# A change to a kernel

A Trainium2 kernel in raw Bass. Each change is traced through the code before it is run; then its result is given, and at the end why.

## The inputs

From the reference program:

~~~python
D_MODEL = 2048
BATCH = 1
SEQ = 512
DEPTH = 1
DEC_BATCH = 8
DEC_SEQ = 16
PAST_LEN = 128
CHUNK = 64
SSM_WIDTH = D_MODEL // 2
SSM_GROUP = 16
SSM_GROUPS = SSM_WIDTH // SSM_GROUP
SSM_STATE = 64
HEAD_DIM = 64
N_HEADS = (D_MODEL // 2) // HEAD_DIM
N_KV_HEADS = max(1, N_HEADS // 8)
GQA_GROUP = N_HEADS // N_KV_HEADS
ATTN_WIDTH = N_HEADS * HEAD_DIM
KV_WIDTH = N_KV_HEADS * HEAD_DIM
WINDOW = 128
BAND_CHUNKS = -(-WINDOW // CHUNK)
SCALE = HEAD_DIM ** -0.5
N_BUCKETS = 32
MAX_DISTANCE = 128
EPS = 1e-6
IN_WIDTH = 2 * SSM_WIDTH + 2 * ATTN_WIDTH + 2 * KV_WIDTH + 2 * D_MODEL
SPLITS = (SSM_WIDTH,
          2 * SSM_WIDTH,
          2 * SSM_WIDTH + ATTN_WIDTH,
          2 * SSM_WIDTH + ATTN_WIDTH + KV_WIDTH,
          2 * SSM_WIDTH + ATTN_WIDTH + 2 * KV_WIDTH,
          2 * SSM_WIDTH + 2 * ATTN_WIDTH + 2 * KV_WIDTH,
          2 * SSM_WIDTH + 2 * ATTN_WIDTH + 2 * KV_WIDTH + D_MODEL)
kernel_name = "hybrid_s5_swa_sink_stream_step"
~~~

The reference program's inputs, by name, type and shape:

~~~text
x_prompt: float32 [1, 512, 2048]
x_sample: float32 [8, 16, 2048]
cache_k: float32 [1, 8, 128, 2, 64]
cache_v: float32 [1, 8, 128, 2, 64]
state_ssm_re: float32 [1, 8, 64, 64]
state_ssm_im: float32 [1, 8, 64, 64]
norm_gain: float32 [1, 2048]
w_in: float32 [1, 2048, 8448]
ssm_a_re: float32 [1, 64, 64]
ssm_a_im: float32 [1, 64, 64]
ssm_log_dt: float32 [1, 64]
ssm_b_re: float32 [1, 64, 64, 16]
ssm_b_im: float32 [1, 64, 64, 16]
ssm_c_re: float32 [1, 64, 16, 64]
ssm_c_im: float32 [1, 64, 16, 64]
ssm_d: float32 [1, 1024]
w_glu: float32 [1, 1024, 1024]
b_glu: float32 [1, 1024]
q_gain: float32 [1, 64]
k_gain: float32 [1, 64]
attn_sinks: float32 [1, 16]
rel_bias: float32 [32, 16]
w_out_a: float32 [1, 1024, 2048]
w_out_b: float32 [1, 1024, 2048]
w_o: float32 [1, 2048, 2048]
~~~

## The kernel

This version passes the check below. Parts that the changes do not touch are left out, as marked.

~~~python
from contextlib import ExitStack
import concourse.bass as bass
from concourse import mybir
F32 = mybir.dt.float32
F32R = mybir.dt.float32r
ALU = mybir.AluOpType
ACT = mybir.ActivationFunctionType
AX = mybir.AxisListType
ds = bass.ds
P = 128
D = 2048
KT = D // P
PROMPT, SB, ST = 512, 8, 16
TOK = PROMPT + SB * ST
HALF = TOK // 2
TT = TOK // P
WB = 512
W = 1024
HT = W // P
GROUPS, CH, NS = 64, 16, 64
PAIRS = GROUPS // 2
STEP = 8
NCH = TOK // STEP
PCH = PROMPT // STEP
BLK = 8
HD, QC, BAND, PAD = 64, 64, 192, 128
SKEYS = PAD + ST
KVW = PAD + TOK
SCALE = HD ** -0.5
EPS = 1e-6
# ... lines 31 to 33 left out
U_K, U_V, U_Q, U_Z, U_G, U_GLU, U_OUT, U_WO = 8, 9, 10, 18, 34, 66, 70, 86
TWO_PI = 6.283185307179586
ROUND = 12582912.0
# ... lines 37 to 42 stand in the diff
        self.eng, self.sem, self.base, self.n = eng, sem, 0, 0
    def inc(self, ins):
        ins.then_inc(self.sem, 1)
        self.n += 1
    def wait(self):
        self.eng.wait_ge(self.sem, self.base + self.n)
    def loop(self, i, per):
        self.start = self.base + self.n
        self.base, self.n, self.per = self.start + i * per, 0, per
    def end(self, count):
        assert self.n == self.per, (self.n, self.per)
        self.base, self.n = self.start + self.per * count, 0
def build(nc, xT, gain, wts, cst, onehot, rel_tab, sinks, sinks_s, a_re, a_im, log_dt, b_re, b_im, c_re, c_im,
# ... lines 56 to 61 left out
    q_scr = dram("q_scr", (16, HD, TOK))
    k_scr = dram("k_scr", (2, HD, KVW))
    v_scr = dram("v_scr", (KVW, P))
# ... lines 65 to 72 left out
    def at(name, off, shape, dt=F32):
        return nc.alloc_sbuf_tensor_at(name, shape, dt, offset=SBUF0 + 4 * off)
    X, M, R, T, E, S = 0, 20480, 30720, 43008, 48128, 50688
# ... lines 76 to 92 left out
    powers = at("powers", M, [P, BLK, 2, 2, (STEP + 1) * CH])
    bT = at("bT", M + 4608, [P, BLK, 2, P])
    kk = at("kk", M + 6656, [P, 2, P])
# ... lines 96 to 120 left out
    raw = [at(f"raw{i}", R + 2048 * i, [P, D]) for i in range(2)]
    w_hi = [at(f"w_hi{i}", R + 4096 + 4096 * i, [P, D], F32R) for i in range(2)]
# ... lines 123 to 129 stand in the diff
    bim = at("bim", T + 3328, [P, PAIRS, CH])
    cre = at("cre", T + 3840, [P, PAIRS, CH])
# ... lines 132 to 143 left out
    Eb = [at(f"E{i}", E + 640 * i, [P, TOK]) for i in range(4)]
    Yb = [at(f"Y{t}", E + WB * t, [P, WB]) for t in range(TT)]
    rinv = at("rinv", S, [P, TOK])
# ... lines 147 to 153 stand in the diff
    def small(name, shape):
        nonlocal small_at
# ... lines 156 to 159 left out
    qgc = small("qgc", [P, 1])
    kgc = small("kgc", [P, 1])
# ... lines 162 to 174 left out
    tab = small("tab", [32, 16])
    diag = small("diag", [P, CH])
# ... lines 177 to 183 stand in the diff
        ps = ctx.enter_context(nc.psum_tensor("ps", [P, 8, 512], F32))
        x_loaded = [sem(f"x_loaded{k}") for k in range(KT)]
# ... lines 186 to 188 left out
        w_hi_done, w_split = sem("w_hi_done"), sem("w_split")
# ... lines 190 to 192 left out
        proj_done, half_done, acc_free = sem("proj_done"), sem("half_done"), sem("acc_free")
# ... lines 194 to 200 left out
        mats_ready = sem("mats_ready")
        kk_ready, kk_copied, kk_sum = sem("kk_ready"), sem("kk_copied"), sem("kk_sum")
# ... lines 203 to 211 stand in the diff
        v_ready, v_evac = sem("v_ready"), [sem(f"v_evac{p}") for p in range(2)]
# ... lines 213 to 239 left out
        def halves(t):
            return t.rearrange("p (h n) -> p h n", h=2)
        def tiles(*parts):
            return [t[:, k, :] for t in parts for k in range(t.shape[1])]
        x_tiles = tiles(x_hi), tiles(x_lo)
# ... lines 245 to 268 left out
        def _(spe):
            def load(n, slot):
                spe.dma_start(raw[slot][:], wts[ds(n, 1)].rearrange("a p n -> (a p) n")).then_inc(w_loaded[slot], 16)
# ... lines 272 to 276 left out
            for q in range(4):
                if q < 3:
                    spe.wait_ge(part_split, 2 * q + 1)
                else:
                    spe.wait_ge(w_split, 1)
                spe.dma_start(raw[0][:, quarter(q)], wts[2][:, quarter(q)]).then_inc(part_loaded[8 + q], 16)
            for t, src in ((tab, rel_tab), (hot, onehot)):
                spe.dma_start(t[:], src).then_inc(small_loaded, 16)
            spe.wait_ge(w_split, 2)
# ... lines 286 to 292 stand in the diff
                              log_dt[g2:g2 + 1, :].broadcast_to([64, PAIRS])).then_inc(ssm_loaded, 16)
                spe.dma_start(sk[64 * g2:64 * g2 + 64, :], sinks[g2:g2 + 1, :].broadcast_to([64, 8])).then_inc(ssm_loaded, 16)
            for h in range(8):
                spe.dma_start(skS[16 * h:16 * h + 16, :], sinks_s[h:h + 1, :].broadcast_to([16, 2])).then_inc(ssm_loaded, 16)
            def next_unit(n, p):
                spe.wait_ge(w_split, n - 1)
# ... lines 299 to 373 left out
        def _(pe):
            def k_tile(outs, p, k, k0, nk, act_tiles):
                c = (k0 + k) * P
                hi, lo = act_tiles
# ... lines 378 to 384 left out
            def product(outs, p, k0, nk, act_tiles, before=None):
                for k in range(nk):
                    if before is not None:
# ... lines 388 to 397 stand in the diff
                    last = nc.tensor.matmul(ps[:, bank + h, 0:HALF], weights[:], src[:, h * HALF:(h + 1) * HALF],
                                            start=True, stop=True)
                return last
            def parts_of_unit2(k):
                if k in (0, 4, 8):
                    pe.wait_ge(part_split, 6 + k // 4 + 1)
                if k == 12:
                    pe.wait_ge(w_split, 3)
            for k in range(KT):
                for p in range(2):
# ... lines 408 to 413 left out
                    if k == KT - 1:
                        last.then_inc(proj_done, 1)
# ... lines 416 to 418 left out
            nc.tensor.matmul(ps[0:16, 6, 0:RELW], tab[:], hot[:], start=True, stop=True).then_inc(rel_ready, 1)
# ... lines 420 to 494 stand in the diff
                    pe.wait_ge(v_evac[b % 2], b // 2)
                for j in range(4):
                    for g2 in range(2):
                        for ri in range(2):
                            col = (2 * (j % 2) + ri) * NCH
                            last = nc.tensor.matmul(ps[64 * g2:64 * g2 + 64, 4 + 2 * (b % 2) + j // 2, col:col + NCH],
# ... lines 501 to 510 stand in the diff
                for g in range(8):
                    out = ps[:, 6 + g % 2, (g // 2) * NCH:(g // 2 + 1) * NCH]
# ... lines 513 to 515 left out
            def scores(c, kv):
                pe.wait_ge(qk_loaded, 128 * c + 64 * kv + 64)
# ... lines 518 to 529 left out
            def weigh(bank):
                for keys, pt in ((Vm, PTm), (Vt, PTt)):
                    for par in range(2):
                        last = nc.tensor.matmul(
                            ps[64 * par:64 * par + 64, bank, 0:256].rearrange("p (j q) -> p j q", j=4), keys[:],
                            pt[:].rearrange("k (j a q) -> k j a q", j=4, a=2)[:, :, par, :],
                            start=keys is Vm, stop=keys is Vt)
# ... lines 537 to 552 stand in the diff
                weigh(4)
                turn()
                pe.wait_ge(smp_loaded, 80 * c + 80)
                for kv in range(2):
                    last = nc.tensor.matmul(ps[:, 5, kv * SKEYS:(kv + 1) * SKEYS],
# ... lines 558 to 564 stand in the diff
                for kv in range(2):
# ... lines 566 to 573 left out
                for kv in range(2):
                    for keys, pt in ((Vsm, PTsm), (Vst, PTst)):
                        for par in range(2):
                            last = nc.tensor.matmul(
# ... lines 578 to 580 left out
                                start=keys is Vsm, stop=keys is Vst)
# ... lines 582 to 592 stand in the diff
            glu_unit(U_GLU + 1, 1)
            glu_unit(U_GLU + 2, 0)
# ... lines 595 to 601 stand in the diff
                ready = (lambda k: pe.wait_ge(bra_split, k + 1)) if first else None
                product(acc4(p, 1), p, HT, HT, bra_tiles, ready).then_inc(proj_done, 1)
# ... lines 604 to 608 left out
            def wo_tile(p, k, t):
                hi, lo = mix_tiles[0][k][:, P * t:P * t + P], mix_tiles[1][k][:, P * t:P * t + P]
# ... lines 611 to 616 left out
            def wo_unit(b, kg):
                n = U_WO + 4 * b + kg
# ... lines 619 to 630 stand in the diff
                else:
                    rest = range(4 * kg, 4 * kg + 4)
                for k in rest:
                    if b == 0:
                        pe.wait_ge(mix_split, k + 1)
                    for t in range(TT):
                        if b and k == 0:
                            pe.wait_ge(y_free, TT * (b - 1) + t + 1)
# ... lines 639 to 646 left out
        def _(act):
            def A(out, in_, func, **kw):
                return nc.scalar.activation(out, in_, func, **kw)
            def load(out, src, s):
                act.dma_start(out, src).then_inc(s, 16)
            def hi(n, p, k):
                act.wait_ge(w_loaded[p], 16 * k + 16 * p - 16)
                act.wait_ge(proj_done, n - 1)
                A(w_hi[p][:], raw[p][:], ACT.Copy).then_inc(w_hi_done, 1)
# ... lines 656 to 685 left out
            act.wait_ge(x_split, KT)
            act.wait_ge(x_sq, KT)
            for p in range(2):
                act.wait_ge(proj_done, p + 1)
                A(halves(u_raw[p][:]), acc(p), ACT.Copy).then_inc(acc_free, 1)
            def root(var, count):
# ... lines 692 to 697 stand in the diff
            act.wait_ge(rel_ready, 1)
            A(fsb[:], ps[0:16, 6, 0:RELW], ACT.Copy).then_inc(rel_copied, 1)
            def store_u(n, p, i, split=True):
                if split:
                    hi(n + 2, p, i + 1)
                act.wait_ge(acc_free, n + 1)
                act.dma_start(u_scr[ds(n, 1)].rearrange("a p n -> (a p) n"), Eb[p][:]).then_inc(u_stored[p], 16)
            def kk_evac(i):
# ... lines 706 to 722 stand in the diff
                              kk[:]).then_inc(blk_stored, 16)
            for p in range(2):
                act.wait_ge(u_first, p + 1)
                act.dma_start(u_scr[p], Eb[p][:]).then_inc(u_stored[p], 16)
            hi(4, 0, 2)
            act.wait_ge(ssm_loaded, SSM * 16)
            A(sp["dt"][:], sp["dt"][:], ACT.Exp).then_inc(par_act, 1)
            act.wait_ge(par_dve, 1)
            A(sp["mag"][:], sp["arg"][:], ACT.Exp).then_inc(par_act, 1)
            act.wait_ge(par_dve, 2)
            A(sp["sn"][:], sp["rs"][:], ACT.Sin).then_inc(par_act, 1)
# ... lines 734 to 808 stand in the diff
                if b == 4:
                    gate_z(1, 0)
                act.wait_ge(v_ready, b + 1)
                if b % 2 == 0:
                    A(V_part(b), V_psum(b), ACT.Copy).then_inc(v_evac[0], 1)
# ... lines 814 to 987 left out
        def _(dve):
            v = nc.vector
            st = Steps(dve, dve_step)
            for k in range(KT):
# ... lines 992 to 996 left out
                if k:
                    if k > 1:
                        st.wait()
                    ins = v.tensor_tensor(ssum[:], ssum[:], sq[k % 2][:], ALU.add)
# ... lines 1001 to 1005 left out
            def tt(out, a, b, op):
                st.inc(v.tensor_tensor(out, a, b, op))
            def ts(out, a, c1, c2, o1, o2=None):
                st.inc(v.tensor_scalar(out, a, c1, c2, o1, o2) if o2 is not None else v.tensor_scalar(out, a, c1, None, o1))
            def inverse_root(var, count):
                dve.wait_ge(root_ready, count + 1)
                st.inc(v.reciprocal(sq[0][:], sq[0][:]))
                st.wait()
                dve.wait_ge(var_ready, count + 1)
                tt(sq[1][:], var[:], sq[0][:], ALU.mult)
                st.wait()
                tt(sq[1][:], sq[1][:], sq[0][:], ALU.mult)
                st.wait()
                ts(sq[1][:], sq[1][:], -0.5, 1.5, ALU.mult, ALU.add)
# ... lines 1020 to 1029 stand in the diff
                    return row(t).unsqueeze(2).to_broadcast([P, BLK, CH])
                def bc4(t):
# ... lines 1032 to 1048 left out
                for g2 in range(2):
                    r = slice(64 * g2, 64 * g2 + 64)
# ... lines 1051 to 1056 stand in the diff
                    nxt = power(k + 1)
                    tt(nxt[:, :, :, 0], pt1[:, :, :, 0], pt2[:, :, :, 1], ALU.add)
                    ins = v.tensor_tensor(nxt[:, :, :, 1], pt1[:, :, :, 1], pt2[:, :, :, 0], ALU.subtract)
# ... lines 1060 to 1062 left out
                    else:
                        ins.then_inc(mats_ready, 1)
            def skip_term(i):
                tt(dI[:], diag[:].unsqueeze(1).broadcast_to([P, 2, CH]), dsk[:, 2 * i:2 * i + 2].unsqueeze(2).to_broadcast([P, 2, CH]),
                   ALU.mult)
                dve.wait_ge(kk_copied, i + 1)
                st.wait()
                v.tensor_tensor(kk[:, :, 0:CH], kk[:, :, 0:CH], dI[:], ALU.add).then_inc(kk_sum, 1)
# ... lines 1071 to 1074 left out
            def evac_u(n, p, i):
                dve.wait_ge(proj_done, n + 1)
                dve.wait_ge(u_stored[p], 16 * i)
                scale_u(p, acc(p)).then_inc(acc_free, 1)
# ... lines 1079 to 1145 left out
            ts(nskS[:], skS[:], -1.0, None, ALU.mult)
# ... lines 1147 to 1206 stand in the diff
                tt(rc1[:], src, lr8[:], ALU.mult)
                tt(rc2[:], src, li8[:], ALU.mult)
                st.wait()
                tt(rc1[:], rc1[:], V[:, :, :, ds(c, 1)].rearrange("p j r o -> p j (r o)"), ALU.add)
                st.wait()
                tt(dst, rc1[:], rc2[:, :, ::-1], ALU.add)
# ... lines 1213 to 1221 stand in the diff
                dve.wait_ge(v_ready, b + 1)
                v.tensor_copy(V_part(b), V_psum(b)).then_inc(v_evac[1], 1)
# ... lines 1224 to 1346 left out
                tt(za, za, G_t[m].rearrange("p (s k) -> p s k", s=STEP), ALU.mult)
# ... lines 1348 to 1354 stand in the diff
                for t in BRB_AT[m]:
# ... lines 1356 to 1361 left out
            def mix(i, m, p):
                dve.wait_ge(proj_done, U_OUT + m + 1)
                dve.wait_ge(gate_loaded[p], 32 * i + 32)
# ... lines 1365 to 1371 stand in the diff
                dve.wait_ge(mix_hi_done, t + 1)
# ... lines 1373 to 1385 left out
            for b in range(4):
                for t in range(TT):
                    if t < TT - 1:
                        dve.wait_ge(y_tile, (TT - 1) * b + t + 1)
                    else:
                        dve.wait_ge(proj_done, U_WO + 4 * b + 4)
                    dve.wait_ge(res_loaded[t], 16 * b + 16)
                    v.tensor_tensor(Yb[t][:], ps[:, t, :], Yb[t][:], ALU.add).then_inc(y_free, 1)
def skew(flat, rows, width):
# ... lines 1395 to 1401 stand in the diff
    import concourse.bacc as bacc
# ... lines 1403 to 1409 left out
    w_in = units(a["w_in"][0], KT, 66)
# ... lines 1411 to 1417 stand in the diff
        return np.moveaxis(t, 0, 2).reshape((P, PAIRS) + t.shape[3:])
    cst = np.zeros((3, P, P), np.float32)
    cst[0] = np.eye(P)
    cst[1] = np.kron(np.eye(2), np.ones((HD, HD)))
    cst[2, :, 0:CH] = np.tile(np.eye(CH), (8, 1))
# ... lines 1423 to 1455 left out
    def kv(t):
        t = t.reshape(2, HD, 2 * P)
# ... lines 1458 to 1463 stand in the diff
~~~

## The check

Each version is built for the chip and then run in the instruction-level simulator with its race detector on. The run must end, and the outputs must be finite and agree with the reference within bounds. A version can fail by a data race, a semaphore race, a deadlock, NaN or inf, wrong values, a read of memory that it has not written, or a refusal by the build. The simulator fills memory that was never written with NaN and refuses most reads of bytes that still belong to an earlier tile.

## Change 1, to the kernel above

~~~diff
--- before.py
+++ after.py
@@ -37,6 +37,9 @@
 PI_IN = 3.1415925
 SBUF0 = 16512
 C_AT = (8, 11, 13, 16)
+NTOK = 10
+SSM_BANK = (6, 7, 5, 6)
+KV_BANK = (0, 1, 4, 2, 3)
 BRB_AT = ((), (), (0, 1), (2, 3), (4, 5), (6, 7), (), ())
 class Steps:
     def __init__(self, eng, sem):
@@ -123,7 +126,7 @@
     w_lo = [at(f"w_lo{i}", R + 6144 + 4096 * i, [P, D], F32R) for i in range(2)]
     sq = [at(f"sq{i}", T + 640 * i, [P, TOK]) for i in range(2)]
     ssum = at("ssum", T + 1280, [P, TOK])
-    k_norm = at("k_norm", T + 1280, [P, TOK])
+    k_norm = at("k_norm", T + 640, [P, TOK])
     sp = {n: at(f"sp_{n}", T + 1920 + 32 * i, [P, PAIRS]) for i, n in enumerate(
         "are aim dt arg mag ang t k ks r rc rs sn cs den lr li nr cr ci x1 x2 p2r p2i p4r p4i y1 y2".split())}
     bre = at("bre", T + 2816, [P, PAIRS, CH])
@@ -147,7 +150,6 @@
     Qp = at("Qp", S + 640, [P, 4, QC])
     Hst = at("Hst", S + 1152, [P, 8, NCH])
     ident = at("ident", S + 1792, [P, P])
-    bones = at("bones", S + 1920, [P, P])
     lr8 = at("lr8", S + 2048, [P, PAIRS, 2])
     li8 = at("li8", S + 2112, [P, PAIRS, 2])
     small_at = S + 2176
@@ -177,7 +179,11 @@
     zeros = at("zeros", E + 2056, [P, P])
     fsb = at("fsb", E + 2184, [16, RELW])
     ones = at("ones", E, [P, P])
-    vN = at("vN", E + 1920, [P, 5, P])
+    kvb = at("kvb", E + 1280, [P, TT, 2 * P])
+    q_tok = [at(f"q_tok{i}", (E, T + 2560)[i], [P, TT, WB]) for i in range(2)]
+    sq_tok = [at(f"sq_tok{i}", (T + 1280, M + 9344)[i], [P, WB]) for i in range(2)]
+    hvar, hroot, htmp = [at(n, T + 1792 + 40 * i, [P, 8 * TT]) for i, n in enumerate(("hvar", "hroot", "htmp"))]
+    rt = at("rt", T + 1912, [P, TT])
     with ctx:
         def sem(name):
             return ctx.enter_context(nc.semaphore(name))
@@ -203,9 +209,12 @@
         bt_ready, bt_copied = sem("bt_ready"), sem("bt_copied")
         blk_stored, c_stored = sem("blk_stored"), sem("c_stored")
         u_stored = [sem(f"u_stored{p}") for p in range(2)]
-        sq_done, norm_ready, normed = sem("sq_done"), sem("norm_ready"), sem("normed")
         var_ready, root_ready = sem("var_ready"), sem("root_ready")
-        v_trans, v_copied = sem("v_trans"), sem("v_copied")
+        tok_ready, tok_var, tok_root, tok_scale = sem("tok_ready"), sem("tok_var"), sem("tok_root"), sem("tok_scale")
+        tok_tile, tok_free = sem("tok_tile"), sem("tok_free")
+        sq_done, sq_read, hvar_ready, hroot_ready = sem("sq_done"), sem("sq_read"), sem("hvar_ready"), sem("hroot_ready")
+        k_normed, k_turned, k_copied = sem("k_normed"), sem("k_turned"), sem("k_copied")
+        q_normed, q_turned, q_copied = sem("q_normed"), sem("q_turned"), sem("q_copied")
         k_stored, v_stored, q_stored = sem("k_stored"), sem("v_stored"), [sem(f"q_stored{p}") for p in range(2)]
         pads_stored = sem("pads_stored")
         u_loaded, bst_loaded = sem("u_loaded"), [sem(f"bst_loaded{p}") for p in range(2)]
@@ -286,7 +295,7 @@
             load(3, 1)
             for t, src in ((sp["are"], a_re), (sp["aim"], a_im), (bre, b_re), (bim, b_im), (cre, c_re),
                            (cim, c_im), (dsk, dskip), (bcol, bglu), (qgc, qg), (kgc, kg),
-                           (ident, cst[0]), (bones, cst[1]), (diag, cst[2][:, 0:CH])):
+                           (ident, cst[0]), (diag, cst[2][:, 0:CH])):
                 spe.dma_start(t[:], src).then_inc(ssm_loaded, 16)
             for g2 in range(2):
                 spe.dma_start(sp["dt"][64 * g2:64 * g2 + 64, :],
@@ -388,10 +397,12 @@
                         before(k)
                     last = k_tile(outs, p, k, k0, nk, act_tiles)
                 return last
-            def in_unit(n, p, before=None, whole=True):
+            def in_unit(n, p, before=None, whole=True, free=None):
                 if whole:
                     pe.wait_ge(w_split, n + 1)
-                pe.wait_ge(acc_free, n - 1)
+                if free is None:
+                    free = n - 1
+                pe.wait_ge(acc_free, free)
                 product(acc(p), p, 0, KT, x_tiles, before).then_inc(proj_done, 1)
             def sum_squares(src, bank, weights):
                 for h in range(2):
@@ -420,75 +431,132 @@
             pe.wait_ge(ssum_done, 1)
             pe.wait_ge(prep, 2)
             sum_squares(ssum, 4, ones).then_inc(ss_ready, 1)
+            for t in range(TT):
+                last = nc.tensor.matmul(ps[:, 7, t:t + 1], ssum[:, P * t:P * t + P], ones[:, 0:1], start=True, stop=True)
+            last.then_inc(tok_ready, 1)
             def ssm_mats(i):
                 pe.wait_ge(mats_ready, i + 1)
                 for jj in range(2):
                     for ri in range(2):
                         for q in range(4):
                             j = 4 * jj + q
-                            last = nc.tensor.matmul(ps[32 * q:32 * q + 32, 4, jj * P:(jj + 1) * P],
+                            last = nc.tensor.matmul(ps[32 * q:32 * q + 32, 5, jj * P:(jj + 1) * P],
                                                     bdiag[:, j, ri, :], powers[:, j, 0, ri, 0:P],
                                                     start=(ri == 0), stop=(ri == 1))
                 last.then_inc(kk_ready, 1)
-                for half in range(2):
-                    if half:
+                for part in range(4):
+                    if part == 2:
                         pe.wait_ge(kk_copied, i + 1)
-                    for j in range(4):
+                    if part == 3:
+                        pe.wait_ge(bt_copied, 4 * i + 1)
+                    for j in range(2):
                         for ri in range(2):
-                            s = 2 * j + ri
-                            last = nc.tensor.transpose(ps[:, (6, 4)[half] + s // 4, (s % 4) * P:(s % 4 + 1) * P],
-                                                       powers[:, 4 * half + j, 1, ri, 0:P], ident[:])
+                            last = nc.tensor.transpose(ps[:, SSM_BANK[part], (2 * j + ri) * P:(2 * j + ri + 1) * P],
+                                                       powers[:, 2 * part + j, 1, ri, 0:P], ident[:])
                     last.then_inc(bt_ready, 1)
             in_unit(2, 0, parts_of_unit2, False)
             in_unit(3, 1)
             in_unit(4, 0)
             in_unit(5, 1)
+            in_unit(6, 0)
             pe.wait_ge(ssm_loaded, SSM * 16)
             pe.wait_ge(rel_copied, 1)
             pe.wait_ge(var_ready, 1)
+            pe.wait_ge(tok_var, 1)
             ssm_mats(0)
-            in_unit(6, 0)
             in_unit(7, 1)
-            pe.wait_ge(bt_copied, 2)
-            ssm_mats(1)
-            in_unit(U_K, 0)
-            in_unit(U_V, 1)
-            pe.wait_ge(bt_copied, 4)
-            ssm_mats(2)
-            def k_and_v(k):
+            def tok_product(out, p, k, t, c, width):
+                hi, lo = x_tiles[0][k][:, P * t:P * t + P], x_tiles[1][k][:, P * t:P * t + P]
+                for act, w in ((hi, w_hi), (hi, w_lo), (lo, w_hi)):
+                    last = nc.tensor.matmul(out, act, w[p][:, c:c + width],
+                                            start=(k == 0 and act is hi and w is w_hi),
+                                            stop=(k == KT - 1 and act is lo))
+                return last
+            def kv_tile(k, t):
+                return tok_product(ps[:, KV_BANK[t], 0:2 * P], k // 8, k, t, k % 8 * 2 * P, 2 * P)
+            pe.wait_ge(acc_free, 7)
+            for g in range(2):
+                pe.wait_ge(w_split, U_K + g + 1)
+                if g == 0:
+                    for k in range(6):
+                        for t in range(3):
+                            kv_tile(k, t)
+                    pe.wait_ge(acc_free, 8)
+                    for k in range(6):
+                        for t in range(3, TT):
+                            kv_tile(k, t)
+                for k in range(8 * g if g else 6, 8 * g + 8):
+                    if k == 13:
+                        pe.wait_ge(bt_copied, 4)
+                        ssm_mats(1)
+                    for t in range(TT):
+                        last = kv_tile(k, t)
+                        if k == KT - 1 and t < TT - 1:
+                            last.then_inc(tok_tile, 1)
+                last.then_inc(proj_done, 1)
+            def turn_k():
+                pe.wait_ge(bt_copied, 8)
+                pe.wait_ge(k_normed, 1)
+                for t in range(TT):
+                    last = nc.tensor.transpose(ps[:, 5 + t // 4, (t % 4) * P:(t % 4 + 1) * P], kvb[:, t, 0:P], ident[:])
+                last.then_inc(k_turned, 1)
+            def turn_q(b, first):
+                pe.wait_ge(q_normed, TT * b + TT)
+                pe.wait_ge(q_copied, 4 * b + first)
+                for r in range(2):
+                    for t in range(TT):
+                        i = TT * r + t
+                        last = nc.tensor.transpose(ps[:, 5 + i // 4, (i % 4) * P:(i % 4 + 1) * P],
+                                                   q_tok[b][:, t, P * (first + r):P * (first + r) + P], ident[:])
+                    last.then_inc(q_turned, 1)
+            def q_before(b, k):
+                if b == 0:
+                    if k == 5:
+                        turn_k()
+                    if k == 9:
+                        pe.wait_ge(k_copied, 1)
+                        ssm_mats(2)
+                else:
+                    if k == 5:
+                        pe.wait_ge(bt_copied, 12)
+                        ssm_mats(3)
+                    if k == 10:
+                        pe.wait_ge(bt_copied, 16)
+                        turn_q(0, 0)
+                    if k == 13:
+                        turn_q(0, 2)
+            for b in range(2):
+                for k in range(KT):
+                    n, p = U_Q + 4 * b + k // 4, k // 4 % 2
+                    if k % 4 == 0:
+                        pe.wait_ge(w_split, n + 1)
+                    q_before(b, k)
+                    for i in range(TT):
+                        t = KV_BANK[i] if b == 0 and k == 0 else i
+                        if k == 0:
+                            pe.wait_ge(tok_free, TT * b + i + 1)
+                        last = tok_product(ps[:, t, :], p, k, t, (k % 4) * WB, WB)
+                        if k == KT - 1 and t < TT - 1:
+                            last.then_inc(tok_tile, 1)
+                    if k % 4 == 3:
+                        last.then_inc(proj_done, 1)
+            def last_turns(k):
                 if k == 2:
-                    pe.wait_ge(bt_copied, 6)
-                    pe.wait_ge(sq_done, 1)
-                    sum_squares(Eb[2], 4, bones).then_inc(norm_ready, 1)
-                    pe.wait_ge(acc_free, U_V + 1)
-                    for j in range(5):
-                        last = nc.tensor.transpose(ps[:, 6 + j // 4, (j % 4) * P:(j % 4 + 1) * P],
-                                                   Eb[1][:, j * P:(j + 1) * P], ident[:])
-                    last.then_inc(v_trans, 1)
-            def squares_of(j):
-                def before(k):
-                    if k == 4:
-                        pe.wait_ge(bt_copied, 8)
-                        for p in range(2):
-                            pe.wait_ge(sq_done, j + p + 2)
-                            pe.wait_ge(var_ready, j + p + 1)
-                            sum_squares(Eb[2 + p], 4 + 2 * p, bones).then_inc(norm_ready, 1)
-                return before
-            in_unit(U_Q, 0, k_and_v)
-            in_unit(U_Q + 1, 1)
-            pe.wait_ge(var_ready, 2)
-            pe.wait_ge(v_copied, 2)
-            ssm_mats(3)
-            with pe.Fori(1, 4) as i:
-                in_unit(U_Q + 2 * i, 0, squares_of(2 * i - 2))
-                in_unit(U_Q + 2 * i + 1, 1)
-            in_unit(U_Z, 0, squares_of(6))
-            in_unit(U_Z + 1, 1)
+                    turn_q(1, 0)
+                if k == 6:
+                    turn_q(1, 2)
+            pe.wait_ge(tok_free, 2 * TT + 2)
+            in_unit(U_Z, 0, free=8)
+            pe.wait_ge(tok_free, 2 * TT + 4)
+            in_unit(U_Z + 1, 1, last_turns, free=8)
+            def z_unit(n, p):
+                in_unit(n, p, free=n - 1 - NTOK)
             pe.wait_ge(u_loaded, 16 * 8)
-            pe.wait_ge(normed, 9)
+            pe.wait_ge(q_copied, 8)
+            pe.wait_ge(tok_free, 3 * TT)
             for b in range(8):
                 if b == 4:
-                    in_unit(U_Z + 2, 0)
+                    z_unit(U_Z + 2, 0)
                 if b % 2 == 0:
                     pe.wait_ge(bst_loaded[b // 2 % 2], 16 * (b // 4 + 1))
                 if b >= 2:
@@ -501,10 +569,10 @@
                                                     Bst[b // 2 % 2][:, 4 * (b % 2) + j, ri, 64 * g2:64 * g2 + 64],
                                                     U[:, 2 * (4 * b + j) + g2, :], start=True, stop=True)
                 last.then_inc(v_ready, 1)
-            in_unit(U_Z + 3, 1)
+            z_unit(U_Z + 3, 1)
             with pe.Fori(2, 8) as i:
                 for p in range(2):
-                    in_unit(U_Z + 2 * i + p, p)
+                    z_unit(U_Z + 2 * i + p, p)
             def y_unit(c):
                 pe.wait_ge(y_loaded, 272 * c + 272)
                 pe.wait_ge(h_staged, 64 * c + 64)
@@ -537,16 +605,16 @@
                 last.then_inc(pv_done, 1)
             with pe.Fori(0, 8) as c:
                 n = U_G + 4 * c
-                in_unit(n, 0)
+                z_unit(n, 0)
                 y_unit(c)
                 pe.wait_ge(o_copied, 3 * c + 1)
                 scores(c, 0)
-                in_unit(n + 1, 1)
+                z_unit(n + 1, 1)
                 pe.wait_ge(gelu_done, c + 1)
                 pe.wait_ge(probs, 3 * c + 1)
                 turn()
                 scores(c, 1)
-                in_unit(n + 2, 0)
+                z_unit(n + 2, 0)
                 pe.wait_ge(pt_copied, 3 * c + 1)
                 pe.wait_ge(probs, 3 * c + 2)
                 pe.wait_ge(vb_loaded, 64 * c + 32)
@@ -558,7 +626,7 @@
                                             Qs[:, 8 * kv:8 * kv + 8, :].rearrange("p a q -> p (a q)"),
                                             Ks[:, kv, :], start=True, stop=True)
                 last.then_inc(scored, 1)
-                in_unit(n + 3, 1)
+                z_unit(n + 3, 1)
                 pe.wait_ge(pt_copied, 3 * c + 2)
                 pe.wait_ge(probs, 3 * c + 3)
                 smp = Sb[:].rearrange("p j s -> p (j s)")
@@ -582,11 +650,11 @@
                 last.then_inc(pv_done, 1)
             def glu_unit(n, p, first=False):
                 pe.wait_ge(w_split, n + 1)
-                pe.wait_ge(acc_free, n - 1)
+                pe.wait_ge(acc_free, n - 1 - NTOK)
                 ready = (lambda k: pe.wait_ge(g_split, k + 1)) if first else None
                 product(acc4(p, 0), p, 0, HT, g_tiles, ready).then_inc(half_done, 1)
                 if first:
-                    pe.wait_ge(acc_free, n)
+                    pe.wait_ge(acc_free, n - NTOK)
                 product(acc4(p, 1), p, HT, HT, g_tiles).then_inc(proj_done, 1)
             glu_unit(U_GLU, 0, True)
             pe.wait_ge(o_copied, 25)
@@ -595,7 +663,7 @@
             glu_unit(U_GLU + 3, 1)
             def out_unit(n, p, first=False):
                 pe.wait_ge(w_split, n + 1)
-                pe.wait_ge(acc_free, n - 1)
+                pe.wait_ge(acc_free, n - 1 - NTOK)
                 if first:
                     pe.wait_ge(brb_split, HT)
                 product(acc4(p, 0), p, 0, HT, brb_tiles)
@@ -619,12 +687,12 @@
                 p = kg % 2
                 pe.wait_ge(w_split, n + 1)
                 if b == 0 and kg == 0:
-                    pe.wait_ge(acc_free, U_WO - 1)
+                    pe.wait_ge(acc_free, U_WO - 1 - NTOK)
                     for k in range(2):
                         pe.wait_ge(mix_split, k + 1)
                         for t in range(4):
                             wo_tile(p, k, t)
-                    pe.wait_ge(acc_free, U_WO)
+                    pe.wait_ge(acc_free, U_WO - NTOK)
                     for k in range(2):
                         last = wo_tile(p, k, 4)
                     rest = range(2, 4)
@@ -692,6 +760,8 @@
                 act.wait_ge(var_ready, count + 1)
                 A(sq[0][:], var[:], ACT.Sqrt).then_inc(root_ready, 1)
             root(rinv, 0)
+            act.wait_ge(tok_var, 1)
+            A(rt[:], hvar[:, 0:TT], ACT.Sqrt).then_inc(tok_root, 1)
             act.wait_ge(w_loaded[1], 16)
             act.wait_ge(proj_done, 2)
             A(w_hi[1][:], raw[1][:], ACT.Copy).then_inc(w_hi_done, 1)
@@ -706,17 +776,16 @@
                 if i:
                     act.wait_ge(blk_stored, 32 * i)
                 act.wait_ge(kk_ready, i + 1)
-                A(kk[:], ps[:, 4, 0:2 * P].rearrange("p (j n) -> p j n", j=2), ACT.Copy).then_inc(kk_copied, 1)
+                A(kk[:], ps[:, 5, 0:2 * P].rearrange("p (j n) -> p j n", j=2), ACT.Copy).then_inc(kk_copied, 1)
             def bt_evac(i):
-                for half in range(2):
-                    act.wait_ge(bt_ready, 2 * i + half + 1)
-                    b0 = (6, 4)[half]
-                    dst = bT[:, 4 * half:4 * half + 4].rearrange("p (b j) r n -> p b j r n", b=2)
-                    src = ps[:, b0:b0 + 2, :].rearrange("p b (j r n) -> p b j r n", j=2, r=2)
-                    A(dst[:, :, :, 0], src[:, :, :, 0], ACT.Copy)
-                    A(dst[:, :, :, 1], src[:, :, :, 1], ACT.Copy, scale=-1.0).then_inc(bt_copied, 1)
+                for part in range(4):
+                    act.wait_ge(bt_ready, 4 * i + part + 1)
+                    dst = bT[:, 2 * part:2 * part + 2]
+                    src = ps[:, SSM_BANK[part], :].rearrange("p (j r n) -> p j r n", j=2, r=2)
+                    A(dst[:, :, 0], src[:, :, 0], ACT.Copy)
+                    A(dst[:, :, 1], src[:, :, 1], ACT.Copy, scale=-1.0).then_inc(bt_copied, 1)
             def ssm_store(i):
-                act.wait_ge(bt_copied, 2 * i + 2)
+                act.wait_ge(bt_copied, 4 * i + 4)
                 act.dma_start(b_scr[:, ds(BLK * i, BLK)], bT[:]).then_inc(blk_stored, 16)
                 act.wait_ge(kk_sum, i + 1)
                 act.dma_start(m_scr.rearrange("g c n -> (g c) n").rearrange("(m q) n -> q m n", q=P)[:, 2 * i:2 * i + 2],
@@ -734,75 +803,103 @@
             A(sp["cs"][:], sp["rc"][:], ACT.Sin).then_inc(par_act, 1)
             store_u(2, 0, 1, False)
             store_u(3, 1, 1)
-            for i in range(2, 4):
-                store_u(2 * i, 0, i)
-                store_u(2 * i + 1, 1, i)
-                kk_evac(i - 2)
-                bt_evac(i - 2)
-                ssm_store(i - 2)
-            def square(n, p, i):
-                hi(n + 2, p, i + 1)
-                act.wait_ge(acc_free, n + 1)
-                A(Eb[2 + p][:], Eb[p][:], ACT.Square).then_inc(sq_done, 1)
+            store_u(4, 0, 2)
+            store_u(5, 1, 2)
+            kk_evac(0)
+            bt_evac(0)
+            store_u(6, 0, 3)
+            ssm_store(0)
+            store_u(7, 1, 3)
+            hi(U_Q, 0, U_Q // 2)
+            kk_evac(1)
+            bt_evac(1)
+            ssm_store(1)
+            def tok_evac(blk, n, dst, src):
+                for t in range(TT):
+                    if t < TT - 1:
+                        act.wait_ge(tok_tile, (TT - 1) * blk + t + 1)
+                    else:
+                        act.wait_ge(proj_done, n + 1)
+                    A(dst[:, t, :], src(t), ACT.Copy, scale=rt[:, t:t + 1]).then_inc(tok_free, 1)
             act.wait_ge(pads_stored, 16 * 3)
             act.wait_ge(f_stored, 16)
-            def store_q(i, p):
-                act.wait_ge(normed, 2 * i + p + 2)
-                act.dma_start(q_scr[ds(4 * i + 2 * p, 2)].rearrange("a d n -> (a d) n"), Eb[p][:]).then_inc(q_stored[p], 16)
-            square(U_K, 0, U_K // 2)
-            kk_evac(2)
-            bt_evac(2)
-            hi(U_V + 2, 1, U_V // 2 + 1)
-            ssm_store(2)
-            act.wait_ge(v_trans, 1)
-            A(vN[:].rearrange("p j n -> p (j n)")[:, 0:512], ps[:, 6, :], ACT.Copy).then_inc(v_copied, 1)
-            A(vN[:, 4, :], ps[:, 7, 0:P], ACT.Copy).then_inc(v_copied, 1)
-            act.wait_ge(v_copied, 2)
-            load(v_scr[PAD:KVW, :].rearrange("(j p) n -> p j n", p=P), vN[:], v_stored)
-            load(v_out, Eb[1][:, PROMPT - P:TOK], v_stored)
+            act.wait_ge(tok_scale, 1)
+            tok_evac(0, U_V, kvb, lambda t: ps[:, KV_BANK[t], 0:2 * P])
+            hi(U_Q + 1, 1, U_Q // 2)
+            act.wait_ge(tok_free, TT)
+            A(sq[0][:].rearrange("p (t n) -> p t n", t=TT), kvb[:, :, 0:P], ACT.Square).then_inc(sq_done, 1)
+            load(v_scr[PAD:KVW, :].rearrange("(j p) n -> p j n", p=P), kvb[:, :, P:2 * P], v_stored)
+            load(v_out.rearrange("p (j n) -> p j n", j=2), kvb[:, 3:5, P:2 * P], v_stored)
+            def head_root(i, count):
+                act.wait_ge(hvar_ready, i + 1)
+                A(hroot[:, 0:count], hvar[:, 0:count], ACT.Sqrt).then_inc(hroot_ready, 1)
+            head_root(0, 2 * TT)
             hi(U_Q + 2, 0, U_Q // 2 + 1)
-            root(Eb[2], 1)
-            kk_evac(3)
-            act.wait_ge(normed, 1)
+            act.wait_ge(k_turned, 1)
+            A(k_norm[:], ps[:, 5:7, :].rearrange("p b n -> p (b n)")[:, 0:TOK], ACT.Copy,
+              scale=kgc[:, 0:1]).then_inc(k_copied, 1)
+            act.wait_ge(k_copied, 1)
             for kv in range(2):
                 load(k_scr[kv, 0:HD, PAD:KVW], k_norm[64 * kv:64 * kv + 64, :], k_stored)
             load(k_out, k_norm[:, PROMPT - P:TOK], k_stored)
+            hi(U_Q + 3, 1, U_Q // 2 + 1)
+            kk_evac(2)
+            bt_evac(2)
+            ssm_store(2)
+            hi(U_Q + 4, 0, U_Q // 2 + 2)
+            def q_squares(b):
+                act.wait_ge(tok_free, TT * b + 2 * TT)
+                for t in range(TT):
+                    m = TT * b + t
+                    if m > 1:
+                        act.wait_ge(sq_read, m - 1)
+                    A(sq_tok[m % 2][:], q_tok[b][:, t, :], ACT.Square).then_inc(sq_done, 1)
+            def store_q(b, first):
+                for r in range(2):
+                    j = 4 * b + first + r
+                    act.wait_ge(q_turned, j + 1)
+                    if j >= 2:
+                        act.wait_ge(q_stored[r], 16 * (j // 2))
+                    A(sq[r][:], ps[:, 5:8, :].rearrange("p b n -> p (b n)")[:, TOK * r:TOK * r + TOK], ACT.Copy,
+                      scale=qgc[:, 0:1]).then_inc(q_copied, 1)
+                    act.wait_ge(q_copied, j + 1)
+                    act.dma_start(q_scr[2 * j:2 * j + 2].rearrange("a d n -> (a d) n"), sq[r][:]).then_inc(q_stored[r], 16)
+            for p in range(2):
+                act.wait_ge(u_stored[p], 64)
+            act.wait_ge(v_stored, 32)
+            act.wait_ge(k_stored, 48)
+            tok_evac(1, U_Q + 3, q_tok[0], lambda t: ps[:, t, :])
+            hi(U_Q + 5, 1, U_Q // 2 + 2)
+            q_squares(0)
+            kk_evac(3)
             bt_evac(3)
-            act.wait_ge(v_stored, 32)
-            def square_q(i, p):
-                act.wait_ge(acc_free, U_Q + 2 * i + p + 1)
-                A(Eb[2 + p][:], Eb[p][:], ACT.Square).then_inc(sq_done, 1)
-            for p in range(2):
-                square_q(0, p)
-            hi(U_Q + 3, 1, U_Q // 2 + 1)
+            head_root(1, 8 * TT)
             ssm_store(3)
-            def finish_q(i):
-                root(Eb[2], 2 * i + 2)
-                store_q(i, 0)
-                root(Eb[3], 2 * i + 3)
-                hi(U_Q + 2 * i + 4, 0, U_Q // 2 + i + 2)
-                store_q(i, 1)
-            def squares_q(i):
-                square_q(i, 0)
-                hi(U_Q + 2 * i + 3, 1, U_Q // 2 + i + 1)
-                square_q(i, 1)
-            finish_q(0)
-            squares_q(1)
-            with act.Fori(2, 4) as i:
-                finish_q(i - 1)
-                squares_q(i)
-            finish_q(3)
+            hi(U_Q + 6, 0, U_Q // 2 + 3)
+            hi(U_Q + 7, 1, U_Q // 2 + 3)
+            store_q(0, 0)
+            store_q(0, 2)
+            hi(U_Z, 0, U_Z // 2)
+            act.wait_ge(mats_ready, 4)
+            tok_evac(2, U_Q + 7, q_tok[1], lambda t: ps[:, t, :])
+            hi(U_Z + 1, 1, U_Z // 2)
+            q_squares(1)
+            head_root(2, 8 * TT)
+            hi(U_Z + 2, 0, U_Z // 2 + 1)
+            store_q(1, 0)
+            store_q(1, 2)
             def gate(func, scr, n, idx, p, i, split=True):
                 if split:
                     hi(n + 2, p, i + 1)
-                act.wait_ge(acc_free, n + 1)
+                act.wait_ge(acc_free, n + 1 - NTOK)
                 A(Eb[p][:], Eb[p][:], func).then_inc(gated, 1)
                 act.wait_ge(gated, idx + 1)
                 act.dma_start(scr, Eb[p][:]).then_inc(z_stored[p], 16)
             def gate_z(i, p, split=True):
                 gate(ACT.Silu, z_scr[ds(2 * i + p, 1)].rearrange("a p n -> (a p) n"), U_Z + 2 * i + p, 2 * i + p, p,
                      U_Z // 2 + i, split)
-            act.wait_ge(k_stored, 48)
+            for p in range(2):
+                act.wait_ge(q_stored[p], 64)
             gate_z(0, 0, False)
             gate_z(0, 1)
             for b in range(8):
@@ -1020,10 +1117,21 @@
                 st.wait()
             dve.wait_ge(ss_ready, 1)
             v.tensor_scalar(halves(rinv[:]), ps[:, 4:6, 0:HALF], 1.0 / D, EPS, ALU.mult, ALU.add).then_inc(var_ready, 1)
+            dve.wait_ge(tok_ready, 1)
+            v.tensor_scalar(hvar[:, 0:TT], ps[:, 7, 0:TT], 1.0 / D, EPS, ALU.mult, ALU.add).then_inc(tok_var, 1)
             inverse_root(rinv, 0)
             tt(rinv[:], sq[0][:], sq[1][:], ALU.mult)
             st.wait()
-            def mats(i):
+            def small_root(var, root, tmp):
+                st.inc(v.reciprocal(root, root))
+                st.wait()
+                tt(tmp, var, root, ALU.mult)
+                st.wait()
+                tt(tmp, tmp, root, ALU.mult)
+                st.wait()
+                ts(tmp, tmp, -0.5, 1.5, ALU.mult, ALU.add)
+                st.wait()
+            def mats(i, at={}):
                 def row(t):
                     return t[:, ds(BLK * i, BLK)]
                 def bc(t):
@@ -1051,6 +1159,8 @@
                     for ri in range(2):
                         ts(bdiag[r, :, ri, CH * g2:CH * g2 + CH], p0[r, :, 1, ri], (1.0, -1.0)[ri], None, ALU.mult)
                 for k in range(STEP):
+                    if k in at:
+                        at[k]()
                     tt(flat4(pt1[:]), flat4(power(k)), bc4(s["lr"]), ALU.mult)
                     tt(flat4(pt2[:]), flat4(power(k)), bc4(s["li"]), ALU.mult)
                     st.wait()
@@ -1147,60 +1257,69 @@
             st.inc(v.memset(bdiag[:], 0.0))
             st.wait()
             def block_free(i):
-                dve.wait_ge(bt_ready, 2 * i)
+                dve.wait_ge(bt_ready, 4 * i)
                 dve.wait_ge(c_stored, 64 * i)
+            def tok_rinv():
+                dve.wait_ge(tok_var, 1)
+                dve.wait_ge(tok_root, 1)
+                small_root(hvar[:, 0:TT], rt[:], htmp[:, 0:TT])
+                v.tensor_tensor(rt[:], rt[:], htmp[:, 0:TT], ALU.mult).then_inc(tok_scale, 1)
+            def head_var(count):
+                v.tensor_scalar(hvar[:, 0:count], hvar[:, 0:count], 1.0 / HD, EPS, ALU.mult, ALU.add).then_inc(hvar_ready, 1)
+            def head_norm(i, count):
+                dve.wait_ge(hvar_ready, i + 1)
+                dve.wait_ge(hroot_ready, i + 1)
+                small_root(hvar[:, 0:count], hroot[:, 0:count], htmp[:, 0:count])
+                tt(hroot[:, 0:count], hroot[:, 0:count], htmp[:, 0:count], ALU.mult)
+                st.wait()
+            def k_squares():
+                dve.wait_ge(tok_scale, 1)
+                dve.wait_ge(sq_done, 1)
+                st.inc(v.tensor_reduce(hvar[:, 0:2 * TT], sq[0][:].rearrange("p (h d) -> p h d", d=HD), AX.X, ALU.add))
+                st.wait()
+                head_var(2 * TT)
+            def k_scale():
+                head_norm(0, 2 * TT)
+                k4 = kvb[:, :, 0:P].rearrange("p t (h d) -> p t h d", h=2)
+                r4 = hroot[:, 0:2 * TT].rearrange("p (t h) -> p t h", h=2).unsqueeze(3).broadcast_to([P, TT, 2, HD])
+                v.tensor_tensor(k4, k4, r4, ALU.mult).then_inc(k_normed, 1)
+            def q_norms(b):
+                for t in range(TT):
+                    m = TT * b + t
+                    dve.wait_ge(sq_done, m + 2)
+                    v.tensor_reduce(hvar[:, 8 * t:8 * t + 8], sq_tok[m % 2][:].rearrange("p (h d) -> p h d", d=HD),
+                                    AX.X, ALU.add).then_inc(sq_read, 1)
+                dve.wait_ge(sq_read, TT * b + TT)
+                head_var(8 * TT)
+                head_norm(b + 1, 8 * TT)
+                for t in range(TT):
+                    q3 = q_tok[b][:, t, :].rearrange("p (h d) -> p h d", d=HD)
+                    v.tensor_tensor(q3, q3, hroot[:, 8 * t:8 * t + 8].unsqueeze(2).to_broadcast([P, 8, HD]),
+                                    ALU.mult).then_inc(q_normed, 1)
             evac_u(3, 1, 1)
-            for i in range(2, 4):
-                if i > 2:
-                    block_free(i - 2)
-                mats(i - 2)
-                for p in range(2):
-                    evac_u(2 * i + p, p, i)
-                skip_term(i - 2)
+            mats(0, {4: lambda: evac_u(4, 0, 2)})
+            evac_u(5, 1, 2)
+            tok_rinv()
+            evac_u(6, 0, 3)
+            skip_term(0)
+            block_free(1)
+            mats(1, {4: lambda: evac_u(7, 1, 3)})
+            skip_term(1)
             block_free(2)
-            mats(2)
+            mats(2, {3: k_squares, 6: k_scale})
+            skip_term(2)
+            block_free(3)
+            mats(3)
+            q_norms(0)
+            skip_term(3)
+            q_norms(1)
             def evac(n, p, wait=None):
                 dve.wait_ge(proj_done, n + 1)
                 if wait is not None:
                     wait()
                 v.tensor_tensor(halves(Eb[p][:]), acc(p), halves(rinv[:]), ALU.mult).then_inc(acc_free, 1)
-            def norm_var(count, p):
-                dve.wait_ge(norm_ready, count + 1)
-                v.tensor_scalar(halves(Eb[2 + p][:]), ps[:, 4 + 2 * p:6 + 2 * p, 0:HALF], 1.0 / HD, EPS,
-                                ALU.mult, ALU.add).then_inc(var_ready, 1)
-            def norm(count, p, gcolumn, out):
-                inverse_root(Eb[2 + p], count + 1)
-                tt(sq[0][:], sq[0][:], sq[1][:], ALU.mult)
-                st.wait()
-                v.scalar_tensor_tensor(out=out[:], in0=Eb[p][:], scalar=gcolumn[:, 0:1], in1=sq[0][:],
-                                       op0=ALU.mult, op1=ALU.mult).then_inc(normed, 1)
-            evac(U_K, 0, lambda: dve.wait_ge(u_stored[0], 64))
-            evac(U_V, 1, lambda: dve.wait_ge(u_stored[1], 64))
-            skip_term(2)
-            block_free(3)
-            mats(3)
-            norm_var(0, 0)
-            norm(0, 0, kgc, k_norm)
-            for p in range(2):
-                def free():
-                    dve.wait_ge(normed, 1)
-                    dve.wait_ge(v_stored, 32)
-                evac(U_Q + p, p, free)
-            skip_term(3)
-            for p in range(2):
-                norm_var(p + 1, p)
-                norm(p + 1, p, qgc, Eb[p])
-            with dve.Fori(1, 4) as i:
-                st.loop(i - 1, 10)
-                for p in range(2):
-                    evac(U_Q + 2 * i + p, p, lambda: dve.wait_ge(q_stored[p], 16 * i))
-                for p in range(2):
-                    norm_var(2 * i + p + 1, p)
-                    norm(2 * i + p + 1, p, qgc, Eb[p])
-            st.end(3)
             def z_evac(i, p):
                 def wait():
-                    dve.wait_ge(q_stored[p], 64)
                     dve.wait_ge(z_stored[p], 16 * i)
                 evac(U_Z + 2 * i + p, p, wait)
             def chunk_step(c, src, dst):
@@ -1213,9 +1332,11 @@
                 st.wait()
             def hcol(c):
                 return H[:, :, :, ds(c, 1)].rearrange("p j r o -> p j (r o)")
+            dve.wait_ge(q_turned, 4)
             for p in range(2):
                 z_evac(0, p)
-            dve.wait_ge(k_stored, 48)
+            for p in range(2):
+                dve.wait_ge(q_stored[p], 64)
             for b in range(1, 8, 2):
                 if b == 5:
                     z_evac(1, 0)
@@ -1348,7 +1469,7 @@
             st.wait()
             for m in range(HT):
                 if m % 2:
-                    dve.wait_ge(acc_free, U_GLU + m // 2 + 1)
+                    dve.wait_ge(acc_free, U_GLU + m // 2 + 1 - NTOK)
                 else:
                     dve.wait_ge(glu_sig, m // 2 + 1)
                 v.tensor_tensor(Eb[m % 2][:], Eb[m % 2][:], za_in[:, m, :], ALU.mult).then_inc(bra_done, 1)
@@ -1365,7 +1486,7 @@
                 tt(halves(Eb[2 + p][:]), acc4(p, 0), halves(Eb[2 + p][:]), ALU.mult)
                 v.tensor_tensor(halves(Eb[p][:]), acc4(p, 1), halves(Eb[p][:]), ALU.mult).then_inc(acc_free, 1)
                 st.wait()
-                dve.wait_ge(acc_free, U_OUT + m + 1)
+                dve.wait_ge(acc_free, U_OUT + m + 1 - NTOK)
                 v.tensor_tensor(mixed[:, ds(m, 1), :].rearrange("p a n -> p (a n)"), Eb[p][:], Eb[2 + p][:],
                                 ALU.add).then_inc(mix_done, 1)
             def mix_lo_tile(t):
@@ -1395,7 +1516,7 @@
     span = RELW - 1
     return flat[:, QC - 1:QC - 1 + rows * span].rearrange("h (q w) -> q h w", w=span)[:, :, 0:width]
 SMALL = 2
-SSM = 13 + 4 + 8
+SSM = 12 + 4 + 8
 def kernel(**inputs):
     import math
     import numpy as np
@@ -1411,7 +1532,9 @@
     glu = cols(a["w_glu"][0], HT, HT).reshape(4, 2, P, HT, P).transpose(0, 2, 1, 3, 4).reshape(4, P, D)
     ab = np.stack([cols(a["w_out_b"][0], HT, KT), cols(a["w_out_a"][0], HT, KT)], 2).reshape(KT, P, D)
     w_o = a["w_o"][0].reshape(4, 4, P, 4, WB).transpose(3, 0, 2, 1, 4).reshape(KT, P, D)
-    wts = np.concatenate([w_in[0:8], w_in[24:26], w_in[16:24], w_in[8:16], w_in[26:34], w_in[34:66],
+    w_kv = a["w_in"][0][:, 3072:3328].reshape(2, 8, P, 2 * P).transpose(0, 2, 1, 3).reshape(2, P, D)
+    w_q = a["w_in"][0][:, 2048:3072].reshape(4, 4, P, 2, WB).transpose(3, 0, 2, 1, 4).reshape(8, P, D)
+    wts = np.concatenate([w_in[0:8], w_kv, w_q, w_in[8:16], w_in[26:34], w_in[34:66],
                           glu, ab, w_o], 0)
     def by_state(t):
         t = t.reshape((PAIRS, 2, NS) + t.shape[2:])
@@ -1458,6 +1581,7 @@
         return (t[:, :, :P].transpose(2, 0, 1).reshape(1, 1, P, 2, HD),
                 t[:, :, P:].reshape(2, HD, SB, ST).transpose(2, 3, 0, 1).reshape(1, SB, ST, 2, HD))
     kp, ks = kv(r["out_k_out"])
-    vp, vs = kv(r["out_v_out"])
+    v_tok = r["out_v_out"].reshape(P, 2, 2, HD).transpose(1, 0, 2, 3)
+    vp, vs = v_tok[0].reshape(1, 1, P, 2, HD), v_tok[1].reshape(1, SB, ST, 2, HD)
     res = (y[:PROMPT].reshape(1, PROMPT, D), y[PROMPT:].reshape(SB, ST, D), hp[0], hp[1], kp, vp, hs[0], hs[1], ks, vs)
     return tuple(np.ascontiguousarray(t) for t in res)
~~~

### Trace

1. Hunks in order.
- Constants: `NTOK`, `SSM_BANK`, `KV_BANK`.
- SBUF: `k_norm` moves to T+640, `bones` goes, and `kvb`, `q_tok`, `sq_tok`, `hvar`, `hroot`, `htmp`, `rt` arrive in E, T and M.
- Semaphores: the `norm*` and `v_trans`/`v_copied` names go; the `tok_*`, `k_*`, `q_*`, `hvar_ready`, `hroot_ready` and `sq_read` names come.
- SP: one constant load fewer, `SSM` 12+4+8.
- PE: token sums in bank 7, SSM blocks on banks 5-7, token-major K/V and Q on banks 0-4, turns through banks 5-7, `acc_free` counts less 10.
- ACT: new evacuation, squares, roots and stores.
- DVE: small roots, head norms, reordered `mats`.
- Host: `w_kv`, `w_q`, `v_tok` layouts.

2. SBUF spans. `hvar`, `hroot`, `htmp` end at T+1912 and `rt` at T+1917, below `sp` at T+1920. They lie inside `ssum`. Could PE still read `ssum` when `hvar` is written? DVE first waits `tok_ready`, which sits on the last matmul that reads `ssum`; PE matmuls complete in order. Closed. `ones` shares E with `Eb[0]`; that same wait precedes `inverse_root` and the scaling of Eb.

3. `kvb` fills E+1280..2560, over `zeros` and `fsb`. ACT waits `pads_stored` 48 and `f_stored` 16 before `tok_evac(0, ...)`. `q_tok[0]` fills E..E+2560; ACT waits `u_stored` 64 twice, `v_stored` 32 and `k_stored` 48, and has passed `k_turned`, so PE's reads of `kvb` are over. `q_tok[1]` at T+2560 covers `bre` and its neighbours; `mats_ready` 4 precedes its writes. `sq_tok[1]` at M+9344 lies over buffers declared on lines which are left out; no claim is made about it.

4. `sq` reuse. ACT squares K into `sq[0]` after `tok_scale`, past DVE's `rinv` work. `k_norm` is now `sq[1]`; `k_stored` 48 precedes `store_q`. Squares: m=0 and 1 need no wait, m=2 waits `sq_read` 1, m=9 waits 8. DVE waits `sq_done` m+2, the K square being the first. These counts agree.

5. `hvar`/`hroot`. Could `head_root(1)` overwrite `hroot` under `k_scale`? `k_normed` goes to PE, then `k_turned` to ACT, ahead of `head_root(1)`. For `head_root(2)`, the path is `q_normed` 5, `q_turned`, `store_q(0, ...)`. Ordered. Each small operation has `st.wait()` or a named semaphore before its result is used.

6. Accumulator banks. K/V begins at `acc_free` 7, freeing banks 0 and 1 from unit 6; bank 4 was read before `var_ready`. Banks 2 and 3 wait 8. Q at b=0, k=0 visits `KV_BANK[i]` after `tok_free` i+1, exactly the bank of evacuation i. At b=1, `tok_free` 6..10 frees banks 0..4. Z starts at `tok_free` 12 and 14, then uses `acc_free` n-11: unit 20 asks 9, the first Z evacuation. The counts meet.

7. SSM banks. `kk` uses 5; parts use 6, 7, 5, 6. Part 2 waits `kk_copied` i+1, part 3 waits `bt_copied` 4i+1, and later blocks wait 4, 8 and 12. `turn_k` waits 8 and writes 5-6; `ssm_mats(2)` waits `k_copied`. No pair is loose here.

8. Progress. PE at Q b=0, k=5 needs `k_normed`. DVE supplies it inside `mats(2)` at steps 3 and 6, after `tok_evac(0)` and `head_root(0)`; ACT's `hi(U_Q + 2, ...)` asks PE for proj_done 11, which k=3 gives. At k=9, `ssm_mats(2)` needs `kk_evac(2)`; ACT reaches it after `hi(U_Q + 3, ...)`, which asks proj_done 12, given at k=7. At b=1, k=5, `ssm_mats(3)` follows `mats(3)`; ACT's `q_squares(0)` is drained by DVE's `q_norms(0)`. `turn_q(0, 0)` at k=10 needs `q_normed` 5 and `bt_copied` 16. Last, `turn_q(1, 2)` needs `q_copied` 6 from `store_q(1, 0)`; `hi(U_Z + 2, ...)` before it needs proj_done 19, unit U_Z, already done. No cycle appears.

9. Values. Token rows are scaled by `rt`, head sums by 1/HD, and gains per partition after the turn. `w_q` reshapes to half b, four k tiles, width 512, matching `(k % 4) * WB`. `kvb[:, 3:5, ...]` gives v rows 384..639, which `v_tok` unpacks. Each 512-column fp32 product fits one bank.

10. Now the Q turns. PE runs
`last = nc.tensor.transpose(ps[:, 5 + i // 4, ...` with `i = TT * r + t`, and `last.then_inc(q_turned, 1)` stands inside the `r` loop.
For r=0, i=0..3 go to bank 5 and i=4 to bank 6, columns 0:128. Then `q_turned` becomes 1. For r=1, i=5,6,7 go to bank 6, columns 128:512, and i=8,9 to bank 7.

11. ACT in `store_q(0, 0)` waits `q_turned` 1 and reads flat columns 0:640 of banks 5-7: bank 5 and bank 6 columns 0:128. Does anything hold PE's r=1 transposes until that copy ends? PE's only waits are `q_normed` and `q_copied` 4b+first, both before the `r` loop; for first=0, b=0 the latter is 0. Nothing stands between r=0 and r=1. ACT has already passed `hi(U_Q + 7, 1, ...)`, which needs only work up to k=7, so it can be waiting when PE arrives at k=10.

12. Bytes differ, but the bank and all four quadrants are shared. The Trainium skill's PSUM page states that a TensorE write and a ScalarE read of one bank and quadrant collide even at disjoint columns, raise `PSUM_COLLISION`, and give the reader wrong data. Every `turn_q` repeats this: the r=0 copy of bank 6 against i=5..7. The next call's r=0 is protected by `q_copied`, so the gap is only within a call.

13. Weighing. Memory reuse, counts, progress and layouts close on printed lines, apart from the unseen tenant of M+9344. The bank 6 pair is unordered on every schedule, and the engines arrive within one short copy of each other. The forecast is a PSUM bank conflict between PE's second group of Q transposes and ACT's first Q copy. The remaining doubt is whether disjoint columns count as a conflict in the check.

Verdict before the run: it fails with a data race (chance of passing: 31 in 100).

### Result

The version failed with a data race.

~~~text
PsumBankConflict: PSUM bank conflict (core 0): Activation READ(ps) and the earlier PE WRITE(ps) both use PSUM bank 6, partitions 0-31, and nothing orders them: the earlier instruction is PE instruction #1547 and engine Activation is only synchronized with PE instructions through #1544.
Prior Instruction I-2225 :  PE Matmult out=[dt.float32@ps_set+3456:[[4096, 128], [1, 128]]] in=[dt.float32@ident_166_set:[[128, 128], [1, 128]], dt.float32@q_tok0_192_set+1152:[[2560, 128], [1, 128]]] start_tensor_calc=True stop_tensor_calc=True is_transpose=True tile_size=(128, 128) tile_position=(0, 0) 
Current Instruction I-5758 : ACT Activation wait:S[q_turned]>=1 out=[dt.float32@sq0_104_set:[[640, 128], [1, 640]]] in=[dt.float32@ps_set+2560:[[4096, 128], [1, 640]], 0, dt.float32@qgc_171_set:[[1, 128], [1, 1]], 0] func=ActivationFunctionType.Copy  update:S[q_copied]++1
~~~

## Trying a fix

Steps 10 to 12 found this. PE #1547, at `ps_set+3456`, is transpose i=7 in bank 6; `S[q_turned]>=1` synchronizes only through #1544, i=4. The copy must wait for both groups of its `turn_q` call; waiting on Activation covers every call without stalling PE.

~~~diff
--- before.py
+++ after.py
@@ -858,5 +858,5 @@
                 for r in range(2):
                     j = 4 * b + first + r
-                    act.wait_ge(q_turned, j + 1)
+                    act.wait_ge(q_turned, 4 * b + first + 2)
                     if j >= 2:
                         act.wait_ge(q_stored[r], 16 * (j // 2))
~~~

The waits become 2, 4, 6 and 8, each the last increment of its `turn_q` call, so all ten transposes precede either copy. The next call already waits for both copies through `q_copied`. No cycle arises: PE needs nothing from Activation between its two groups. The main risk is a second fault in the later phases, where loads and buffers on left-out lines may meet `q_tok[1]` or `sq_tok[1]`. Chance of passing: 77 in 100.

The patched version passed the check.

The patched version passed, which confirms that waiting for 2, 4, 6 and 8 closes the fault without a deadlock; it was not run on a chip. This is a cure: in every `turn_q` call both copies now follow all ten transposes. It gives up the overlap of the first copy with the second group, bank 7's i=8 and 9 included. The token-major layout stays whole. The feared second fault in the later phases did not appear.

## Why change 1 failed

The rule comes from the message and from the Trainium skill's PSUM page: two engines that share a bank and quadrant need an order between them, even at disjoint columns. Before the change Q was not transposed, and V's five transposes raised `v_trans` once, after the last, so ACT's copies followed them all.

A chip would be harmed when the accesses overlap: that page measures `PSUM_COLLISION` and wrong data in the reader.

The trace in hindsight. The forecast was right, and steps 10 to 12 decided it. Step 13's "within one short copy of each other" was a guess about timing that the message does not show. Its doubt whether disjoint columns count is settled: columns 0:128 against 384:512 were refused. Step 3 left the bytes at M+9344 open because lines are left out; the patch does not move `sq_tok[1]`, and the check of the patched version reported no fault there.

To carry over. When a PE result is packed across PSUM banks and signalled in parts, list the banks and quadrants of each part: if the reader of one part touches a bank and quadrant that another part writes, it needs an order against those writes too, whatever the columns.
